# A change to a kernel

A Trainium2 kernel in raw Bass. Each change is traced through the code before it is run; then its result is given, and at the end why.

## The inputs

From the reference program:

~~~python
D_MODEL = 1024
BATCH = 1
SEQ = 1024
DEPTH = 2
DEC_BATCH = 8
DEC_SEQ = 1
PAST_LEN = 1024
PAGE_SIZE = 128
N_EVEN = (DEPTH + 1) // 2
N_ODD = DEPTH // 2
DH_A = 64
H_A = (D_MODEL // 2) // DH_A
H_IDX = 8
D_IDX = 64
TOPK_MAX = 256
QBLK = 128
NUM_BUCKETS = 32
MAX_DISTANCE = 128
H_R = 4
DV_R = (D_MODEL // 2) // H_R
DK_R = DV_R // 2
RET_CHUNK = 128
ROPE_BASE = 10000.0
D_INNER = 2 * D_MODEL
P_SSM = 64
NH_SSM = D_INNER // P_SSM
G_SSM = 8
HPG = NH_SSM // G_SSM
N_STATE = 128
CONV_W = 4
CONV_DIM = D_INNER + 2 * G_SSM * N_STATE
SSD_CHUNK = 128
D_FF = 4 * D_MODEL
EPS = 1e-6
EVEN_SIZES = (H_A * DH_A, H_A * DH_A, H_A * DH_A, H_IDX * D_IDX, D_IDX, H_IDX,
              H_R * DK_R, H_R * DK_R, H_R * DV_R, H_R * DV_R)
EVEN_IN = sum(EVEN_SIZES)
EVEN_OUT = H_A * DH_A + H_R * DV_R
ODD_SIZES = (D_INNER, CONV_DIM, NH_SSM)
ODD_IN = sum(ODD_SIZES)
kernel_name = 'dsa_retention_ssd_hybrid_step'
~~~

The reference program's inputs, by name, type and shape:

~~~text
x_prompt: float32 [1, 1024, 1024]
x_sample: float32 [8, 1, 1024]
cache_k: float32 [1, 80, 128, 8, 64]
cache_v: float32 [1, 80, 128, 8, 64]
cache_idx_k: float32 [1, 80, 128, 64]
state_ret: float32 [1, 8, 4, 64, 128]
state_conv: float32 [1, 8, 3, 4096]
state_ssm: float32 [1, 8, 32, 64, 128]
page_table: int32 [8, 8]
rel_bias: float32 [32, 8]
norm_mix: float32 [2, 1024]
norm_mlp: float32 [2, 1024]
norm_final: float32 [1024]
w_in_even: float32 [1, 1024, 3656]
w_out_even: float32 [1, 1024, 1024]
w_in_odd: float32 [1, 1024, 6176]
conv_w: float32 [1, 4, 4096]
conv_b: float32 [1, 4096]
dt_bias: float32 [1, 32]
a_log: float32 [1, 32]
d_skip: float32 [1, 32]
ssm_norm: float32 [1, 2048]
w_out_odd: float32 [1, 2048, 1024]
w_up: float32 [2, 1024, 4096]
w_down: float32 [2, 4096, 1024]
~~~

## The kernel

This version passes the check below. Parts that the changes do not touch are left out, as marked.

~~~python
from contextlib import ExitStack, contextmanager
import numpy as np
import concourse.bass as bass
from concourse import mybir
F32 = mybir.dt.float32
F32R = mybir.dt.float32r
I32 = mybir.dt.int32
BF16 = mybir.dt.bfloat16
U8 = mybir.dt.uint8
ALU = mybir.AluOpType
ACT = mybir.ActivationFunctionType
AX_X = mybir.AxisListType.X
P = 128
# ... lines 14 to 16 left out
NBLK = SEQ // P
NS = 8
# ... lines 19 to 23 left out
DH = 64
HA = 8
HIDX = 8
# ... lines 27 to 45 left out
    def __init__(self, sem, count=0):
        self.sem, self.count, self.reg = sem, count, None
# ... lines 48 to 109 left out
class Build:
# ... lines 111 to 117 left out
        self.psum = ctx.enter_context(nc.psum_tensor("psum", [P, 8, 512], F32))
# ... lines 119 to 128 left out
        self.act_base = self.top
# ... lines 130 to 142 left out
    def sem(self, name):
        self.names += 1
        sem = self.nc.alloc_semaphore(name=f"{name}_{self.names}")
        self.stage_sems.append(sem)
        return sem
# ... lines 148 to 155 left out
    def take(self, name, shape, dt=F32):
        n = 2 if dt == BF16 else 4
        for s in shape[1:]:
            n *= s
        self.names += 1
        t = self.nc.alloc_sbuf_tensor_at(f"{name}_{self.names}", shape, dt, offset=self.top)
        self.top += (n + 31) // 32 * 32
        assert self.top <= self.end, (name, self.top, self.end)
        return t
    def bank(self, n, rows=P, cols=512):
        return self.psum[0:rows, n, 0:cols]
    def load_weights(self, sp, u, par, src, width=P, held=False):
# ... lines 168 to 171 left out
    def split_high(self, act, u, par, width=P):
        act.wait_ge(self.s_w_loaded[par], u * 8 + (16 - 8 * par))
        act.wait_ge(self.s_tile, u * 3 + 3)
        self.nc.scalar.copy(self.wh[:, par, :, 0:width], self.wf[:, par, :, 0:width]).then_inc(self.s_w_high, 1)
# ... lines 176 to 200 left out
    def multiply_part(self, pe, u, par, high, low, ks):
        nc = self.nc
        for k in ks:
            for t in range(NT):
                for n, (w, a) in enumerate(((self.wh, high), (self.wh, low), (self.wl, high))):
# ... lines 206 to 211 left out
    def tile(self, par, t, rows=P):
        return self.psum[0:rows, 3 * par + t, 0:TT]
AHEAD = 2
def load_ahead(B, sp, w):
    for e in range(AHEAD):
        B.load_weights(sp, B.unit + e, (B.unit + e) % 2, w[e])
def high_ahead(B, act):
    for e in range(AHEAD):
        B.split_high(act, B.unit + e, (B.unit + e) % 2)
def low_ahead(B, pool):
    for e in range(AHEAD):
# ... lines 223 to 225 left out
def load_inputs(B):
    nc = B.nc
    mark = B.top
    B.x_base = B.top
    B.x = B.take("x_sb", [P, KT, TOK])
# ... lines 231 to 235 left out
    s_turned, s_kept = B.sem("block_turned"), B.sem("block_kept")
# ... lines 237 to 242 left out
    with nc.Block() as block:
        @block.sync
        def _(sp):
# ... lines 246 to 251 left out
            with nc.allow_non_contiguous_dma("norm gains, once"):
                for n, g in enumerate((B.i["norm_mix"][0], B.i["norm_mlp"][0], B.i["norm_mix"][1],
# ... lines 254 to 257 left out
        def _(act):
            for blk in range(NBLK + 1):
                w = cols(blk).stop - cols(blk).start
                act.wait_ge(s_kept, 2 * blk + 2)
# ... lines 262 to 276 left out
        def _(pe):
# ... lines 278 to 290 left out
            for n in range(2 * (NBLK + 1)):
# ... lines 292 to 294 left out
                elif n == 4:
                    pe.wait_ge(s_rows[1], 2 * 16)
                elif n == 8:
                    pe.wait_ge(s_rows[2], 5 * 16)
                if n >= 4:
                    pe.wait_ge(s_kept, n - 3)
# ... lines 301 to 306 left out
                ins.then_inc(s_turned, 1)
# ... lines 308 to 312 left out
        def _(dve):
            for n in range(2 * (NBLK + 1)):
                blk, half = n // 2, n % 2
                rows = P if blk < NBLK else NS
                dve.wait_ge(s_turned, n + 1)
                nc.vector.tensor_copy(
                    B.x[:, 4 * half:4 * half + 4, blk * P:blk * P + rows],
                    B.psum[:, n % 4, :].rearrange("p (j c) -> p j c", j=4)[:, :, 0:rows]).then_inc(s_kept, 1)
    B.top = x_end
    return mark
class Norm:
    SLOTS = 4
    def __init__(self, B, gain, width=P, keep=None):
        self.B, self.gain, self.width, self.keep = B, gain, width, keep
# ... lines 327 to 330 left out
        B.top = mark
# ... lines 332 to 343 left out
    def act(self, act):
        B, nc = self.B, self.B.nc
# ... lines 346 to 351 left out
        for k in range(KT):
            act.wait_ge(self.s_tmp, k + 1)
            nc.scalar.copy(B.hh[:, k, :], self.buf[:, k % self.SLOTS, :]).then_inc(self.s_high, 1)
    def pe(self, pe):
        self.multiply_first(pe)
    def multiply_first(self, pe):
        B, nc = self.B, self.B.nc
# ... lines 359 to 361 left out
        for k in range(KT):
            pe.wait_ge(self.s_high, k + 1)
            self.await_low(pe, k)
            for t in range(NT):
                out = B.psum[0:self.width, 3 * self.par + t, 0:TT]
                for n, (w, a) in enumerate(((B.wh, B.hh), (B.wh, B.hl), (B.wl, B.hh))):
# ... lines 368 to 372 left out
        B, nc = self.B, self.B.nc
# ... lines 374 to 388 left out
        B, nc = self.B, self.B.nc
        B.split_low(pool, self.u, self.par, self.width)
class Fold:
    def __init__(self, B, gain, pair):
        self.B, self.gain = B, gain
        self.high, self.low = pair if pair else (None, None)
        mark = B.top
        B.top = B.fold_base
# ... lines 397 to 399 left out
        B.top = mark
# ... lines 401 to 404 left out
        B, nc = self.B, self.B.nc
# ... lines 406 to 419 left out
        B = self.B
        dve.wait_ge(self.s_high, k + 1)
        B.nc.vector.scalar_tensor_tensor(out=self.low[:, k, :], in0=B.x[:, k, :], scalar=B.gains[:, self.gain, k:k + 1],
                                         in1=self.high[:, k, :].bitcast(F32), op0=ALU.mult,
                                         op1=ALU.subtract).then_inc(self.s_low, 1)
    def first_unit(self, pe, u, width=P):
        B, nc = self.B, self.B.nc
# ... lines 427 to 430 left out
        for k in range(KT):
            pe.wait_ge(self.s_high, k + 1)
            pe.wait_ge(self.s_low, k + 1)
            for t in range(NT):
                for n, (w, a) in enumerate(((B.wh, self.high), (B.wh, self.low), (B.wl, self.high))):
# ... lines 436 to 443 left out
        B, nc = self.B, self.B.nc
# ... lines 445 to 452 left out
        B, nc = self.B, self.B.nc
# ... lines 454 to 461 left out
class Mlp:
    GROUPS = 4
    def __init__(self, B, layer, norm, pair, U0, after=None):
        self.B, self.norm, self.U0, self.after = B, norm, U0, after
# ... lines 466 to 477 left out
        B = self.B
# ... lines 479 to 489 left out
        B, last = self.B, self.GROUPS - 1
# ... lines 491 to 499 left out
        B, norm, last = self.B, self.norm, self.GROUPS - 1
# ... lines 501 to 534 left out
    def act(self, act, kept=None, behind=None):
        B, nc, last = self.B, self.B.nc, self.GROUPS - 1
        def high(g, j, e):
            B.split_high(act, self.unit(g, j, e), self.par(e))
        def up(g, j, e, split=True):
            if split:
                high(g, j, e + 1)
            for t in range(NT):
# ... lines 543 to 547 left out
                nc.scalar.copy(self.uh[:, bass.ds(j * 2 + e, 1), tcols(t)].rearrange("p o c -> p (o c)"),
# ... lines 549 to 571 left out
        for k in range(KT):
            if k + 1 < KT:
                high(last, 0, 9 + k)
            elif behind is not None:
# ... lines 576 to 583 left out
        B, nc, last = self.B, self.B.nc, self.GROUPS - 1
# ... lines 585 to 617 left out
class Rows:
    def __init__(self, B, fold):
        self.B, self.fold = B, fold
        mark = B.top
        B.top = B.act_base
        self.rows = B.take("y_rows_sb", [P, NBLK + 1, D_MODEL])
        self.gain = B.take("final_gain_rows_sb", [P, D_MODEL])
        self.rstd = B.take("row_rstd_sb", [P, NBLK + 1])
        B.top = mark
        (self.s_turned, self.s_kept, self.s_sum, self.s_rstd, self.s_y, self.s_gain, self.s_out) = (B.sem(n) for n in (
            "x_tile_turned", "x_rows_kept", "row_squares_summed", "row_rstd", "y_rows", "final_gain_loaded", "y_stored"))
    def turn(self, pe, k, u):
        B, nc = self.B, self.B.nc
        pe.wait_ge(B.s_tile_free, u * 3 + 9)
        for half in range(2):
            n = 2 * k + half
            if n >= 2:
                pe.wait_ge(self.s_kept, n - 1)
# ... lines 636 to 638 left out
            ins.then_inc(self.s_turned, 1)
    def finish(self, pe):
        B, nc, fold = self.B, self.B.nc, self.fold
# ... lines 642 to 651 left out
        ins.then_inc(self.s_turned, 1)
    def kept(self, act, k):
        for half in range(2):
            act.wait_ge(self.s_turned, 2 * k + half + 1)
            self.B.nc.scalar.copy(self.rows[:, 4 * half:4 * half + 4, k * P:(k + 1) * P],
                                  self.B.psum[:, 6 + half, :].rearrange("p (j c) -> p j c", j=4)).then_inc(self.s_kept, 1)
    def act(self, act):
        B, nc = self.B, self.B.nc
        act.wait_ge(self.s_sum, 1)
        for rows, c in ((P, slice(0, NBLK)), (NS, slice(NBLK, NBLK + 1))):
# ... lines 662 to 664 left out
        for rows, c in ((P, slice(0, NBLK)), (NS, slice(NBLK, NBLK + 1))):
            nc.scalar.activation(self.rstd[0:rows, c], self.rstd[0:rows, c], ACT.Exp, scale=-0.5).then_inc(self.s_rstd, 1)
        act.wait_ge(self.s_turned, 2 * KT + 1)
        nc.scalar.copy(self.rows[0:NS, NBLK, :], B.psum[0:NS, 0:2, :].rearrange("p b c -> p (b c)")).then_inc(self.s_kept, 1)
    def dve(self, dve):
# ... lines 670 to 672 left out
        dve.wait_ge(self.s_kept, 2 * KT)
        for blk in range(NBLK + 1):
            rows = P if blk < NBLK else NS
            if blk == NBLK:
                dve.wait_ge(self.s_kept, 2 * KT + 1)
# ... lines 678 to 681 left out
        B = self.B
# ... lines 683 to 708 left out
class BiasLine:
    def __init__(self, B):
        self.B = B
# ... lines 712 to 715 left out
        B.bias_rows = B.nc.dram_tensor("bias_rows_scratch", (P, HA, 384), F32, kind="Internal").ap()
        self.s_in, self.s_bias, self.s_kept, self.s_line = (B.sem(x) for x in (
# ... lines 718 to 722 left out
        B, nc = self.B, self.B.nc
# ... lines 724 to 728 left out
    def dve(self, dve):
        B, nc = self.B, self.B.nc
        dve.wait_ge(self.s_bias, 1)
        nc.vector.tensor_scalar(self.line[:], B.psum[0:HA, 6, 0:384], DH ** 0.5, None, ALU.mult).then_inc(self.s_kept, 1)
        nc.vector.tensor_copy(B.bias_s[:, 0, :], B.psum[:, 7, 0:HA]).then_inc(self.s_kept, 1)
        nc.vector.tensor_copy(B.bias_s[0:NS, 1, :], B.psum[0:NS, 7, 64:64 + HA]).then_inc(self.s_kept, 1)
        dve.wait_ge(self.s_kept, 3)
    def store(self, act):
        act.wait_ge(self.s_kept, 1)
        act.dma_start(self.scratch, self.line[:]).then_inc(self.s_line, 16)
    def spread(self, act):
        act.wait_ge(self.s_line, 16)
        act.dma_start(self.B.bias_rows, bass.AP(tensor=self.scratch.tensor, offset=0,
# ... lines 742 to 744 left out
def indexer(B, norm):
    nc = B.nc
    B.retention_base = B.top
    B.scores_s = B.take("sample_scores_sb", [NS, KEYS_S + 7])
    B.pages = B.take("page_table_sb", [1, NS * PAGES], I32)
    B.flags = B.nc.alloc_sbuf_tensor_at("flags_sb", [P, 3 * 512 * 4], U8, offset=B.top)
    B.qkv_s = B.take("sample_qkv_rows_sb", [NS, 3, 512])
    B.bias_s = B.take("sample_bias_sb", [P, 2, HA])
    B.even_top = B.top
    B.future = B.take("future_sb", [P, P])
    B.scores = B.take("scores_sb", [P, SCORE_COLS])
# ... lines 756 to 774 left out
    s_turned, s_rows, s_w = B.sem("index_k_turned"), B.sem("index_k_rows"), B.sem("index_w_scaled")
# ... lines 776 to 789 left out
    with nc.Block() as block:
        @block.sync
        def _(sp):
# ... lines 793 to 803 left out
            for e in range(AHEAD):
# ... lines 805 to 810 left out
        def _(pool):
# ... lines 812 to 819 left out
            for e in range(AHEAD):
                B.split_low(pool, U0 + 5 + e, (U0 + 5 + e) % 2)
        @block.tensor
        def _(pe):
# ... lines 824 to 828 left out
            for n in range(NBLK + 1):
# ... lines 830 to 832 left out
                if n % 4 == 3 or n == NBLK:
                    ins.then_inc(s_turned, 1)
# ... lines 835 to 879 left out
        def _(act):
            norm.act(act)
            for e in range(1, 5):
# ... lines 883 to 885 left out
                if e >= 1:
                    for t in range(NT):
                        B.await_tile(act, U0 + e - 1, t)
                        nc.scalar.copy(iq[:, e - 1, tcols(t)], B.tile((U0 + e - 1) % 2, t)).then_inc(B.s_tile_free, 1)
# ... lines 890 to 893 left out
            for t in range(NT):
                B.await_tile(act, U0 + 4, t)
                nc.scalar.copy(ikw[0:DH + HIDX, tcols(t)], B.tile((U0 + 4) % 2, t, DH + HIDX)).then_inc(s_small.sem, 1)
                nc.scalar.copy(ik2[64:128, tcols(t)], B.tile((U0 + 4) % 2, t, DH)).then_inc(B.s_tile_free, 1)
# ... lines 898 to 901 left out
            for e in range(2):
                for par in range(2):
                    nc.scalar.copy(iqs[64 * e:64 * e + 64].rearrange("p b (h two) -> p two b h", two=2)[:, par, :, 16 * e:16 * e + 4],
# ... lines 905 to 920 left out
            for e in range(AHEAD):
# ... lines 922 to 931 left out
        def _(dve):
# ... lines 933 to 935 left out
            for n in range(3):
                dve.wait_ge(s_turned, n + 1)
# ... lines 938 to 974 left out
            for b in range(NS // 2):
# ... lines 976 to 980 left out
                for e, own in enumerate((ikw, ik2)):
# ... lines 982 to 992 left out
    B.top = mark
class Threshold:
    BITS = 31
    def __init__(self, B, chains, place):
        self.B, self.chains = B, chains
# ... lines 998 to 1005 left out
        for S in chains:
# ... lines 1007 to 1018 left out
    def counts(self, dve, compare):
        for c, S in enumerate(self.chains):
# ... lines 1021 to 1037 left out
        S = self.chains[c]
        rows, n = S.shape
# ... lines 1040 to 1042 left out
        self.s.up(dve.tensor_tensor_scan(rank, self.B.ones[0:rows, 0:1].to_broadcast([rows, n]), tie,
                                         self.extra[0:rows, c:c + 1], ALU.mult, ALU.add))
        self.settled(dve)
        self.s.up(dve.scalar_tensor_tensor(out=rank, in0=rank, scalar=0.0, in1=tie, op0=ALU.is_gt, op1=ALU.mult))
        self.settled(dve)
        self.s.up(dve.scalar_tensor_tensor(out=S, in0=S, scalar=self.at(c), in1=rank, op0=ALU.is_lt, op1=ALU.add))
        self.settled(dve)
class Samples:
    HALF = 4
# ... lines 1052 to 1059 stand in the diff
    def __init__(self, B):
        self.B = B
        self.s_key = [B.sem(f"key_pages_loaded_{n}") for n in range(self.KRING)]
        self.s_value = [B.sem(f"value_pages_loaded_{n}") for n in range(self.VRING)]
        self.s_qb = [B.sem("q_spread_even"), B.sem("q_spread_odd")]
        (self.s_q, self.s_mul, self.s_prod, self.s_red) = (B.sem(x) for x in (
            "q_stored", "k_times_q", "k_times_q_halved", "page_logits"))
        (self.s_mt, self.s_owned, self.s_ob, self.s_own, self.s_logit, self.s_pmax, self.s_mxt, self.s_dmax, self.s_mb,
# ... lines 1068 to 1071 left out
        self.s_taken, self.s_kept, self.s_col, self.s_colk, self.s_att, self.s_high = (B.sem(x) for x in (
# ... lines 1073 to 1075 left out
        B.top = (B.end - 6400) // 64 * 64
# ... lines 1077 to 1089 left out
        B.top = mark
    def take_ring(self):
        B = self.B
        self.kept = {}
        slots = [B.w_base + 4 * 2 * KT * P * a for a in range(2)]
        slots += [base + 4 * (4 * TOK + a * self.HALF * 512) for base in (B.act_base, B.hl_base) for a in range(2)]
        self.slots = [B.nc.alloc_sbuf_tensor_at(f"value_pages_{r}_sb", [P, self.HALF, 512], F32, offset=o)
                      for r, o in enumerate(slots)]
# ... lines 1098 to 1106 left out
    def number(self, eng, p):
        if eng is not self.B.nc.sync or p < self.KEPT:
# ... lines 1109 to 1146 left out
        B, nc = self.B, self.B.nc
# ... lines 1148 to 1165 left out
    def probs_act(self, act):
        act.wait_ge(self.s_sub, 2)
        flat = self.logit[:].rearrange("p b g h -> p (b g h)")
        self.B.nc.scalar.activation(flat, flat, ACT.Exp).then_inc(self.s_exp, 1)
        self.B.nc.scalar.activation(self.pown[:], self.pown[:], ACT.Exp).then_inc(self.s_exp, 1)
    def probs_dve(self, dve, n):
        B, nc = self.B, self.B.nc
# ... lines 1173 to 1180 left out
        if n == 2:
            prod = self.bias[0:NS].rearrange("p b g h -> p (b g h)")
            step(nc.vector.tensor_tensor(prod, B.qkv_s[:, 0, :], B.qkv_s[:, 1, :], ALU.mult))
# ... lines 1184 to 1236 left out
    def load_values(self, eng, m):
        if m >= self.VRING:
            eng.wait_ge(self.s_taken, m - self.VRING + 1)
        self.load_pages(eng, "cache_v", self.place(m), m, self.s_value[m % self.VRING])
# ... lines 1241 to 1247 left out
        B, nc = self.B, self.B.nc
# ... lines 1249 to 1261 left out
    def to_columns(self, pe, b):
        B, nc = self.B, self.B.nc
        pe.wait_ge(self.s_kept, b + 1)
# ... lines 1265 to 1268 left out
    def values_dve(self, dve, q):
        B, nc = self.B, self.B.nc
        for b in range(NS):
            if q == self.last_at(b) + 2:
# ... lines 1273 to 1275 left out
                nc.vector.tensor_tensor(self.own_cols[:, b % 2, :].rearrange("p (g d) -> p g d", g=HA),
                                        B.psum[:, self.bank(b), :].rearrange("p (g d) -> p g d", g=HA),
                                        self.pick[:].unsqueeze(2).to_broadcast([P, HA, DH]), ALU.mult).then_inc(self.s_kept, 1)
# ... lines 1279 to 1293 left out
    def values_act(self, act, q):
        if q == self.last_at(NS - 1) + 6:
            act.wait_ge(self.s_att, 2)
            self.B.nc.scalar.copy(self.B.hh[:, 0:4, SEQ:TOK], self.att[:]).then_inc(self.s_high, 1)
def project_and_choose(B, smp):
    nc = B.nc
    B.qkv = B.take("qkv_sb", [P, 12, TOK])
    mark = B.top
    stage = B.take("stage_sb", [P, 2, TOK])
    smp.take_ring()
# ... lines 1304 to 1306 left out
    B.r_scratch = nc.dram_tensor("retention_scratch", (12, P, TOK), F32, kind="Internal").ap()
# ... lines 1308 to 1310 left out
    B.s_spill = s_spill = [B.sem("unit_spilled_even"), B.sem("unit_spilled_odd")]
# ... lines 1312 to 1314 left out
    with nc.Block() as block:
        @block.sync
        def _(sp):
            for u in range(UNITS):
                if u >= AHEAD:
                    B.load_weights(sp, U0 + u, par(u), w_qkv[u] if u < 12 else w_r[u - 12])
                if 0 <= u - smp.FIRST < smp.HALVES:
                    smp.load_keys(sp, u - smp.FIRST)
        @block.gpsimd
        def _(pool):
            for u in range(UNITS):
                if u >= AHEAD:
                    B.split_low(pool, U0 + u, par(u))
                if 0 <= u - smp.FIRST < smp.HALVES:
                    smp.multiply_keys(pool, u - smp.FIRST)
# ... lines 1330 to 1335 left out
        def _(act):
            for u in range(UNITS):
                if AHEAD <= u + 1 < UNITS:
                    B.split_high(act, U0 + u + 1, par(u + 1))
                if u >= 14:
                    act.wait_ge(s_spill[u % 2], 16 * ((u - 12) // 2))
                for t in range(NT):
                    B.await_tile(act, U0 + u, t)
                    out = B.qkv[:, u, tcols(t)] if u < 12 else stage[:, u % 2, tcols(t)]
                    nc.scalar.copy(out, B.tile(par(u), t)).then_inc(B.s_tile_free, 1)
                if u == 3:
                    smp.store_q(act, U0 + u)
                if u >= 12:
                    act.wait_ge(B.s_tile_free, (U0 + u) * 3 + 9)
                    act.dma_start(B.r_scratch[u - 12], stage[:, u % 2, :]).then_inc(s_spill[u % 2], 16)
            act.wait_ge(smp.s_q, 64)
        @block.vector
        def _(dve):
            chosen.start(dve)
            m = 0
            for n in range(chosen.BITS + 1):
                chosen.bit(dve, n)
                while m < smp.HALVES and 3 * m + 26 <= 2 * n:
                    smp.sum_keys(dve, m)
                    m += 1
            chosen.surplus(dve)
            for c in range(len(chains)):
                chosen.mark(dve, c)
                if c % 2:
                    smp.sum_keys(dve, m)
                    m += 1
            for m in range(m, smp.HALVES):
                smp.sum_keys(dve, m)
    B.unit += UNITS
    B.top = mark
def keys_and_values(B, smp):
    nc = B.nc
# ... lines 1373 to 1411 stand in the diff
                ins.then_inc(s_turned, 1)
# ... lines 1413 to 1439 stand in the diff
    def __init__(self, B):
        self.B = B
        tile = TOK * 4
        self.qk = B.nc.alloc_sbuf_tensor_at("rotated_sb", [P, 4, TOK], F32, offset=B.act_base + 4 * tile)[:]
        self.sw = B.nc.alloc_sbuf_tensor_at("halves_or_values_sb", [P, 4, TOK], F32, offset=B.act_base + (KT + 4) * tile)[:]
        self.cs = B.nc.alloc_sbuf_tensor_at("cos_sin_sb", [P, 2, TOK], F32, offset=B.w_base)
        self.s_load, self.s_swap, self.s_tab, self.s_turn, self.s_values = (B.sem(x) for x in (
            "parts_loaded", "halves_swapped", "tables_loaded", "rotated", "values_loaded"))
    def load(self, sp, smp):
        B = self.B
        sp.wait_ge(smp.s_taken, smp.HALVES)
        sp.dma_start(self.qk, B.r_scratch[0:4].rearrange("k p c -> p k c")).then_inc(self.s_load, 16)
        for e, name in enumerate(("cos", "sin")):
# ... lines 1453 to 1476 left out
def attend(B, smp):
    nc = B.nc
    mark = B.top
    B.rotary = rotary = Rotary(B)
    spare = B.qkv[:, 8:12, :].rearrange("p k c -> p (k c)")
    logit = spare[:, 0:3072].rearrange("p (s c) -> p s c", s=3)
    more = B.nc.alloc_sbuf_tensor_at("probs_turned_sb", [P, 2, 1024], F32, offset=B.w_base + 2 * 4 * 2 * KT * P)
# ... lines 1484 to 1492 left out
    smp.own_cols = B.take("own_columns_sb", [P, 2, 512])
# ... lines 1494 to 1497 left out
    (s_mask, s_near, s_dot, s_far, s_log, s_prob, s_turned, s_pt, s_pv, s_rden, s_o, s_hi, s_lo) = (
        B.sem(x) for x in ("mask_scaled", "near_mask", "logit_products", "far_logits", "logits", "probs", "probs_turned",
                           "probs_copied", "values_weighted", "sum_inverse", "att", "att_high", "att_low"))
# ... lines 1501 to 1517 left out
        if spread_after(n) is not None:
            spread_place[spread_after(n)] = turned
            turned += 1
    spread_place[NBLK - 1] = turned
    def turn_bank(k):
        return 4 + k % 2
    def copied(n):
        return place[n, len(pieces(n)) - 1] + 1
# ... lines 1526 to 1531 stand in the diff
            sp.wait_ge(B.s_v, 48)
            sp.wait_ge(rotary.s_values, 16)
        @block.gpsimd
        def _(pool):
            def scale_mask(i):
                nc.gpsimd.tensor_scalar(mask(i), mask(i), -BIG, None, ALU.mult).then_inc(s_mask, 1)
            def near_mask(n):
                i, h = seq[n]
# ... lines 1540 to 1561 left out
        def _(pe):
            def dot_pair(q):
# ... lines 1564 to 1571 left out
                if i == 4 and q % PAIRS == 0:
                    pe.wait_ge(smp.s_colk, NS - 1)
# ... lines 1574 to 1583 left out
            def turn(n):
                pe.wait_ge(s_prob, n + 1)
                for m, part in enumerate(pieces(n)):
# ... lines 1587 to 1589 left out
                    for j in part:
                        ins = nc.tensor.transpose(B.psum[:, turn_bank(k), (j % 4) * P:(j % 4 + 1) * P],
                                                  logit[:, n % 3, j * P:(j + 1) * P], B.ident[:])
                    ins.then_inc(s_turned, 1)
            def weigh(q):
# ... lines 1595 to 1599 left out
                for j in range(i + 1):
                    for e in range(2):
                        ins = nc.tensor.matmul(B.psum[64 * e:64 * e + 64, OUT, c], B.vn[:, j, (h + e) * DH:(h + e + 1) * DH],
                                               pt[(2 * q + e) % 3][:, j * P:(j + 1) * P], start=j == 0, stop=j == i)
                ins.then_inc(s_pv, 1)
            def spread_inverse(i):
# ... lines 1606 to 1612 left out
                ins.then_inc(s_turned, 1)
            dot_pair(0)
            for q in range(Q):
# ... lines 1616 to 1623 left out
                smp.values_pe(pe, q)
# ... lines 1625 to 1627 left out
        def _(dve):
            def logits(n):
# ... lines 1630 to 1636 left out
                if n >= 3:
                    dve.wait_ge(s_turned, copied(n - 3))
# ... lines 1639 to 1648 left out
            def inverse(i):
                dve.wait_ge(s_prob, HA * (i + 1))
                if i >= 1:
                    dve.wait_ge(s_turned, spread_place[i - 1] + 1)
# ... lines 1653 to 1659 left out
            for n in range(N):
# ... lines 1661 to 1665 left out
                if n % 2 == 1:
                    smp.values_dve(dve, n // 2)
# ... lines 1668 to 1674 left out
        def _(act):
# ... lines 1676 to 1683 left out
            def copy_turned(n):
                if n >= 3:
                    act.wait_ge(s_pv, (n - 3) // 2 + 1)
                for m, part in enumerate(pieces(n)):
                    k = place[n, m]
                    act.wait_ge(s_turned, k + 1)
                    nc.scalar.copy(pt[n % 3][:, part[0] * P:(part[-1] + 1) * P],
                                   B.psum[:, turn_bank(k), 0:len(part) * P]).then_inc(s_pt, 1)
            def copy_spread(i):
                k = spread_place[i]
                act.wait_ge(s_turned, k + 1)
                if i >= 1:
                    act.wait_ge(s_o, i)
# ... lines 1697 to 1702 stand in the diff
                prob(n)
                if n >= 1:
                    copy_turned(n - 1)
                    if spread_after(n - 1) is not None:
                        copy_spread(spread_after(n - 1))
                if n % 2 == 1:
                    smp.values_act(act, n // 2)
                if h == 4 and i >= 1:
# ... lines 1711 to 1714 left out
    B.top = mark
def retention(B, w_next):
# ... lines 1717 to 1739 left out
    s_turned, s_kept, s_qd = B.sem("kv_turned"), B.sem("kv_rows"), B.sem("q_decayed")
# ... lines 1741 to 1744 left out
    with nc.Block() as block:
# ... lines 1746 to 1762 left out
        def _(act):
            for n in range(NBLK + 1):
                act.wait_ge(s_turned, 2 * n + 1)
                if n < NBLK:
                    nc.scalar.copy(vrow[:, n, :], B.psum[:, 2 * (n % 4), :]).then_inc(s_kept, 1)
                else:
                    nc.scalar.copy(srow[:, 256:768], B.psum[0:NS, 2 * (n % 4), :]).then_inc(s_kept, 1)
                    act.wait_ge(s_turned, 2 * n + 2)
                    nc.scalar.copy(srow[:, 0:256], B.psum[0:NS, 2 * (n % 4) + 1, 0:256]).then_inc(s_kept, 1)
            for n in range(NBLK):
                act.wait_ge(s_o, n + 1)
                nc.scalar.copy(by_parity(o[:, :, n * P:(n + 1) * P]), pairs(2)).then_inc(s_okept, 1)
# ... lines 1775 to 1780 left out
        def _(pool):
# ... lines 1782 to 1784 left out
            pool.wait_ge(s_kept, NBLK + 2)
# ... lines 1786 to 1789 left out
        def _(dve):
            dve.wait_ge(s_tab, 16 * 4)
            for n in range(NBLK):
                dve.wait_ge(s_turned, 2 * n + 2)
# ... lines 1794 to 1827 left out
        def _(pe):
            for n in range(NBLK + 1):
                w = P if n < NBLK else NS
                if n >= 4:
                    pe.wait_ge(s_kept, n - 3)
# ... lines 1833 to 1835 left out
                ins.then_inc(s_turned, 1)
                for j in range(2):
                    ins = nc.tensor.transpose(B.psum[0:w, 2 * (n % 4) + 1, j * P:(j + 1) * P], qk[:, 2 + j, n * P:n * P + w], B.ident[:])
                ins.then_inc(s_turned, 1)
            rows_of = lambda h: slice(64 * (h % 2), 64 * (h % 2) + 64)
            def scores(n):
                if n >= 2:
                    pe.wait_ge(s_scd, n - 1)
                for h in range(HR):
                    ins = nc.tensor.matmul(B.psum[:, 4 * (n % 2) + h % 2, h // 2 * P:(h // 2 + 1) * P], qk[rows_of(h), 2 + h // 2, n * P:(n + 1) * P],
                                           qk[rows_of(h), h // 2, n * P:(n + 1) * P], start=True, stop=True)
                ins.then_inc(s_sc, 1)
            def chunk_state(n):
                if n >= 2:
                    pe.wait_ge(s_state, 2 * n - 2)
                for h in range(HR):
                    ins = nc.tensor.matmul(B.psum[rows_of(h), 6 + n % 2, h // 2 * P:(h // 2 + 1) * P],
                                           kdec[:, n, h * DKR:(h + 1) * DKR], vrow[:, n, h * P:(h + 1) * P], start=True, stop=True)
                ins.then_inc(s_st, 1)
            def chunk_out(n):
# ... lines 1856 to 1862 left out
                for c in range(HR // 2):
                    for h in (2 * c, 2 * c + 1):
                        ins = nc.tensor.matmul(out(h), vrow[:, n, h * P:(h + 1) * P], scd[:, n % 2, h, :], start=True, stop=n == 0)
                    for h in (2 * c, 2 * c + 1) if n >= 1 else ():
                        ins = nc.tensor.matmul(out(h), state[rows_of(h), (n - 1) % 2, h // 2, :], qdb[rows_of(h), n, h // 2, :],
                                               start=False, stop=True)
                ins.then_inc(s_o, 1)
            pe.wait_ge(s_kept, NBLK + 2)
# ... lines 1871 to 1878 left out
            for b in range(NS):
                if b == 4:
                    pe.wait_ge(s_okept, NBLK)
                for h in range(HR):
                    c0 = (b % 2) * 256 + (h // 2) * P
                    ins = nc.tensor.matmul(B.psum[rows_of(h), b // 2, c0:c0 + P], kd[:, b, h * DKR:(h + 1) * DKR],
# ... lines 1885 to 1887 left out
            for b in range(NS):
                if b % 4 == 0:
                    pe.wait_ge(s_new, 2 + b // 2)
                for h in range(HR):
                    ins = nc.tensor.matmul(B.psum[:, 4 + h % 2, (h // 2) * NS + b:(h // 2) * NS + b + 1], st[rows_of(h), b, h // 2, :],
                                           qk[rows_of(h), h // 2, SEQ + b:SEQ + b + 1], start=True, stop=True)
# ... lines 1894 to 1902 left out
    with nc.Block() as block:
        @block.sync
        def _(sp):
            for e in range(AHEAD, 2 * AHEAD):
# ... lines 1907 to 1910 left out
        def _(pe):
# ... lines 1912 to 1928 left out
            pe.wait_ge(B.s_w_high, B.unit + AHEAD)
            pe.wait_ge(B.s_w_low, B.unit + AHEAD + 2)
            pe.wait_ge(B.s_tile_free, B.unit * 3 + 6)
            first = B.unit % 2
            for e in sorted(range(AHEAD), key=lambda e: (first + e) % 2):
# ... lines 1934 to 1954 left out
        def _(act):
# ... lines 1956 to 1967 left out
            for h in range(HR):
                act.wait_ge(s_on, h + 1)
                nc.scalar.copy(B.hh[:, 4 + h, :], o[:, h, :]).then_inc(s_hi, 1)
# ... lines 1971 to 1976 left out
    B.top = mark
class ProjectAdd:
    def __init__(self, B, w, U0, after):
        self.B, self.w, self.U0, self.after = B, w, U0, after
        self.s_x = B.sem("x_rest_loaded")
    X_FIRST = 4
    def sync(self, sp):
        B, U0 = self.B, self.U0
        sp.dma_start(B.x[:, self.X_FIRST:, :], B.x_scratch[:, self.X_FIRST:, :]).then_inc(self.s_x, 16)
        for k in range(2 * AHEAD, KT):
            B.load_weights(sp, U0 + k, (U0 + k) % 2, self.w[k])
    def pool(self, pool):
        B, U0 = self.B, self.U0
        for k in range(1, KT + 1):
            if k >= AHEAD:
                B.split_low(pool, U0 + k, (U0 + k) % 2)
            self.after.pool_tile(pool, k - 1)
    def act(self, act):
        B, U0 = self.B, self.U0
        for k in range(KT):
            if k + 1 >= AHEAD:
                B.split_high(act, U0 + k + 1, (U0 + k + 1) % 2)
            self.after.act_tile(act, k, U0 + k)
    def pe(self, pe):
        B, U0 = self.B, self.U0
        for e in range(AHEAD):
# ... lines 2003 to 2007 left out
        B, U0 = self.B, self.U0
# ... lines 2009 to 2016 left out
def layer_tail(B, layer, projected, norm, pair, after=None, rows=None, steps=None):
# ... lines 2018 to 2059 left out
class Steps:
    POOL_K = (0, 2, 4, 6)
    def __init__(self, B, fold, u):
        self.B, self.fold, self.u, self.par = B, fold, u, u % 2
        B.cw = B.take("conv_weights_sb", [P, 32, CW + 1])
        B.nw = B.take("ssm_norm_sb", [P, 16])
        B.dskip = B.take("d_skip_sb", [P, NH])
# ... lines 2067 to 2069 left out
        (self.s_raw, self.s_bias, self.s_soft, self.s_soft_done, self.s_turned, self.s_rows, self.s_values, self.s_ready,
# ... lines 2071 to 2079 left out
        B.acs_scratch = B.nc.dram_tensor("decay_sum_scratch", (NH, SEQ), F32, kind="Internal").ap()
    def take_lasting(self):
        B, HC = self.B, NBLK * NH
        B.dt = B.take("dt_rows_sb", [P, HC])
        B.acs = B.take("decay_sum_rows_sb", [P, HC])
        B.dend = B.take("decay_to_end_sb", [P, HC])
        B.etot = B.take("chunk_decay_sb", [P, HC])
        B.chs = B.take("sample_channel_values_sb", [P, 16, 2 * NS + 1])
    def take_passing(self, top):
        B, HC = self.B, NBLK * NH
        mark = B.top
        B.top = top
# ... lines 2092 to 2098 left out
        B.top = mark
    def await_low(self, eng, k):
        if k in self.POOL_K:
            eng.wait_ge(self.s_low_pool, self.POOL_K.index(k) + 1)
        else:
            eng.wait_ge(self.s_low_dve, k + 1 - sum(p <= k for p in self.POOL_K))
    def load_small(self, sp):
        B, nc = self.B, self.B.nc
        with nc.allow_non_contiguous_dma("small per-head and per-channel values, once"):
            for n, name in enumerate(("dt_bias", "a_log", "d_skip")):
# ... lines 2109 to 2115 left out
        B, u = self.B, self.u
# ... lines 2117 to 2132 left out
        B = self.B
# ... lines 2134 to 2148 left out
        B = self.B
# ... lines 2150 to 2152 left out
    def second_unit(self, pe):
        B, nc, u, par = self.B, self.B.nc, self.u + 2, self.par
# ... lines 2155 to 2157 left out
        for k in range(KT):
            pe.wait_ge(self.s_high, k + 1)
            self.await_low(pe, k)
            for t in range(NT):
                for n, (w, a) in enumerate(((B.wh, B.hh), (B.wh, B.hl), (B.wl, B.hh))):
# ... lines 2163 to 2167 left out
        B, nc = self.B, self.B.nc
# ... lines 2169 to 2173 left out
    def turn_steps(self, pe):
        B, nc = self.B, self.B.nc
# ... lines 2176 to 2179 left out
        ins.then_inc(self.s_turned, 1)
    def sum_steps(self, pe):
        B, nc, HC = self.B, self.B.nc, NBLK * NH
# ... lines 2183 to 2194 left out
    def act_high(self, act, k):
        B = self.B
        act.wait_ge(self.s_normed, k + 1)
        B.nc.scalar.copy(B.hh[:, k, :], B.x[:, k, :]).then_inc(self.s_high, 1)
    def act_softplus(self, act):
        B, nc, sm = self.B, self.B.nc, self.sm
# ... lines 2201 to 2211 left out
        B, nc = self.B, self.B.nc
# ... lines 2213 to 2219 left out
        B, nc, fold = self.B, self.B.nc, self.fold
# ... lines 2221 to 2243 left out
        B, nc = self.B, self.B.nc
# ... lines 2245 to 2260 left out
    def dve_rows(self, dve):
        B, nc, HC = self.B, self.B.nc, NBLK * NH
        dve.wait_ge(self.s_turned, 1)
# ... lines 2264 to 2266 left out
        B, nc, HC = self.B, self.B.nc, NBLK * NH
# ... lines 2268 to 2277 left out
        B, nc = self.B, self.B.nc
# ... lines 2279 to 2282 left out
def mamba_groups(B, nxt, steps):
# ... lines 2284 to 2290 left out
    steps.hrow_base = B.top
# ... lines 2292 to 2295 left out
    rows = B.take("x_b_rows_sb", [P, 2, 384])
# ... lines 2297 to 2304 left out
    B.top = steps.small_top
    B.hist = B.take("conv_history_sb", [P, 32, NS * (CW - 1)])
# ... lines 2307 to 2311 left out
    B.top = early
    steps.raw = B.take("dt_raw_sb", [NH, TOK])
    B.top = steps.hrow_base
    steps.hrow = B.take("history_rows_sb", [NS * (CW - 1), CONV_DIM])
# ... lines 2316 to 2346 left out
    def rounds(eng, opening, part, *tallies):
        opening()
        if tallies:
            with counted(eng, G - 1, *tallies) as g:
                part(g, g + 1)
        else:
            with eng.Fori(0, G - 1) as g:
                part(g, g + 1)
        part(G - 1, None)
    def rounds_ahead(eng, opening, part, ahead):
        opening()
        with eng.Fori(0, G - 2) as g:
            part(g, g + 1, True)
        part(G - 2, G - 1, False)
        ahead(eng)
        part(G - 1, None, False)
    first_next = U0 + 6 * G
    with nc.Block() as block:
        @block.sync
        def _(sp):
# ... lines 2367 to 2377 left out
            def part(g, nx, more):
                if g is not None:
                    sp.wait_ge(S["chunk_y"], g * NBLK)
                    B.hold(sp)
                    sp.dma_start(bc[:], bass.AP(tensor=B.acs_scratch.tensor, offset=g * (HPG * SEQ),
# ... lines 2383 to 2409 left out
            def ahead(sp):
                for e in range(AHEAD):
                    nxt.load_unit(sp, e)
            rounds_ahead(sp, opening, part, ahead)
        @block.gpsimd
        def _(pool):
# ... lines 2416 to 2453 left out
            def part(g, nx, more):
# ... lines 2455 to 2520 left out
            def ahead(pool):
                for e in range(AHEAD):
                    B.split_low(pool, first_next + e, (first_next + e) % 2)
            rounds_ahead(pool, opening, part, ahead)
# ... lines 2525 to 2527 left out
        def _(pe):
# ... lines 2529 to 2653 left out
            def part(g, nx):
# ... lines 2655 to 2679 left out
        def _(act):
            def evacuate(nx, e, t, bank=0):
                B.await_tile(act, unit(nx, e), t)
                ps = B.psum[:, bank + t, 0:TT]
                if e < 4:
                    nc.scalar.copy(pre[:, e, PAD + t * TT:PAD + (t + 1) * TT], ps).then_inc(B.s_tile_free, 1)
# ... lines 2686 to 2698 left out
            def slot(g, k):
                if k == 0:
                    decays(g, 0)
                if k < NBLK:
# ... lines 2703 to 2709 left out
                    nc.scalar.copy(rows[:, n % 2, :], B.psum[:, 3, 0:384]).then_inc(S["rows_copied"], 1)
# ... lines 2711 to 2746 left out
            def part(g, nx, more):
# ... lines 2748 to 2805 left out
        def _(dve):
# ... lines 2807 to 2915 left out
            def part(g, nx):
# ... lines 2917 to 2958 left out
class ProjectOdd:
# ... lines 2960 to 2997 left out
    def await_low(self, eng, k):
        if k in self.POOL_K:
            eng.wait_ge(self.s_low_pool, self.POOL_K.index(k) + 1)
# ... lines 3001 to 3009 left out
    def make_high(self, act, k):
# ... lines 3011 to 3014 left out
        self.B.nc.scalar.copy(self.high[k // KT][:, k % KT, :], self.source(k)).then_inc(self.s_high, 1)
# ... lines 3016 to 3044 left out
    def add(self, dve, n, t, bank):
# ... lines 3046 to 3050 left out
        else:
            dve.wait_ge(B.s_tile_free, (self.U0 + self.OUT.index(k)) * 3 + t + 7)
# ... lines 3053 to 3134 left out
def build(nc, ins, outs):
    with ExitStack() as ctx:
# ... lines 3137 to 3143 left out
        smp = Samples(B)
# ... lines 3145 to 3189 left out
~~~

## The check

Each version is built for the chip and then run in the instruction-level simulator with its race detector on. The run must end, and the outputs must be finite and agree with the reference within bounds. A version can fail by a data race, a semaphore race, a deadlock, NaN or inf, wrong values, a read of memory that it has not written, or a refusal by the build. The simulator fills memory that was never written with NaN and refuses most reads of bytes that still belong to an earlier tile.

## Change 1, to the kernel above

~~~diff
--- before.py
+++ after.py
@@ -1052,8 +1052,8 @@
     HALVES = NS * PAGES // HALF
     KRING = 3
     VRING = 6
-    AHEAD = 5
-    AHEAD_ACT = 3
+    AHEAD = 3
+    AHEAD_ACT = 2
     FIRST = 7
     BANKS = (1, 7, 3)
     KEPT = 20
@@ -1373,39 +1373,45 @@
     B.vn = B.take("v_rows_sb", [P, NBLK, 512])
     B.bias = B.take("bias_sb", [P, HA, 2 * P])
     mark = B.top
-    KEPT = 4
-    kn = B.take("k_rows_sb", [P, KEPT, 512])
+    kn = B.nc.alloc_sbuf_tensor_at("k_rows_sb", [P, NBLK, 512], F32, offset=B.act_base)
     s_biast = B.sem("bias_tiles_loaded")
-    s_turned, s_kept = B.sem("rows_turned"), B.sem("rows_kept")
-    s_k, B.s_v = [B.sem(f"k_stored_{e}") for e in range(KEPT)], B.sem("v_stored")
-    s_v = B.s_v
+    s_turned, s_by_dve, s_by_act = B.sem("rows_turned"), B.sem("rows_kept_by_vector"), B.sem("rows_kept_by_scalar")
+    B.s_k, B.s_v = B.sem("k_stored"), B.sem("v_stored")
     steps = [(part, NBLK) for part in range(3)] + [(part, b) for part in (1, 2) for b in range(NBLK)]
+    SCALAR = (3, 4, 5, 6, 8, 9, 11, 12, 14, 17)
+    VECTOR = tuple(n for n in range(len(steps)) if n not in SCALAR)
+    def await_kept(eng, n):
+        if n in SCALAR:
+            eng.wait_ge(s_by_act, SCALAR.index(n) + 1)
+        else:
+            eng.wait_ge(s_by_dve, VECTOR.index(n) + 1)
+    def rows_of(n):
+        part, b = steps[n]
+        if b == NBLK:
+            return B.qkv_s[:, part, :], NS
+        return (kn if part == 1 else B.vn)[:, b, :], P
+    def await_place(eng, n):
+        mine = SCALAR if n in SCALAR else VECTOR
+        if n == min(m for m in mine if steps[m][0] == 2 and steps[m][1] < NBLK):
+            for e in range(2):
+                eng.wait_ge(B.s_spill[e], 16 * 6)
     with nc.Block() as block:
         @block.sync
         def _(sp):
             sp.dma_start(B.bias[:], bass.AP(tensor=B.bias_rows.tensor, offset=P - 1,
                                             ap=[[HA * 384 - 1, P], [384, HA], [1, 2 * P]])).then_inc(s_biast, 16)
-            smp.load_values(sp, 3)
-            for n, (part, b) in enumerate(steps):
-                if part == 1 and b < NBLK:
-                    sp.wait_ge(s_kept, n + 1)
-                    if b == NBLK - 2:
-                        smp.load_values(sp, 4)
-                    sp.dma_start(B.o["k_prompt"][0, 0, b * P:(b + 1) * P].rearrange("p h d -> p (h d)"),
-                                 kn[:, b % KEPT, :]).then_inc(s_k[b % KEPT], 16)
-            sp.wait_ge(s_kept, len(steps))
-            sp.dma_start(B.o["v_prompt"][0, 0].rearrange("(n p) h d -> p n (h d)", p=P), B.vn[:]).then_inc(s_v, 16)
-            sp.dma_start(B.o["k_sample"][0].rearrange("b o h d -> (b o) (h d)"), B.qkv_s[:, 1, :]).then_inc(s_v, 16)
-            sp.dma_start(B.o["v_sample"][0].rearrange("b o h d -> (b o) (h d)"), B.qkv_s[:, 2, :]).then_inc(s_v, 16)
+            smp.load_values(sp, 2)
+            for b in range(NBLK):
+                await_kept(sp, 3 + b)
+                sp.dma_start(B.o["k_prompt"][0, 0, b * P:(b + 1) * P].rearrange("p h d -> p (h d)"),
+                             kn[:, b, :]).then_inc(B.s_k, 16)
             sp.wait_ge(s_biast, 16)
-            for e in range(KEPT):
-                sp.wait_ge(s_k[e], 16 * NBLK // KEPT)
         @block.tensor
         def _(pe):
             for n, (part, b) in enumerate(steps):
                 w = P if b < NBLK else NS
                 if n >= 4:
-                    pe.wait_ge(s_kept, n - 3)
+                    await_kept(pe, n - 4)
                 for j in range(4):
                     ins = nc.tensor.transpose(B.psum[0:w, 4 + n % 4, j * P:(j + 1) * P],
                                               B.qkv[:, 4 * part + j, b * P:b * P + w], B.ident[:])
@@ -1413,27 +1419,26 @@
                 smp.probs_pe(pe, n)
         @block.vector
         def _(dve):
-            for n, (part, b) in enumerate(steps):
-                dve.wait_ge(s_turned, n + 1)
-                if b == NBLK:
-                    out, rows = B.qkv_s[:, part, :], NS
-                elif part == 1:
-                    out, rows = kn[:, b % KEPT, :], P
-                    if b >= KEPT:
-                        dve.wait_ge(s_k[b % KEPT], 16 * (b // KEPT))
-                else:
-                    if b == 0:
-                        for e in range(2):
-                            dve.wait_ge(B.s_spill[e], 16 * 6)
-                    out, rows = B.vn[:, b, :], P
-                nc.vector.tensor_copy(out, B.psum[0:rows, 4 + n % 4, :]).then_inc(s_kept, 1)
-                dve.wait_ge(s_kept, n + 1)
+            for n in range(len(steps)):
+                if n in VECTOR:
+                    out, rows = rows_of(n)
+                    dve.wait_ge(s_turned, n + 1)
+                    await_place(dve, n)
+                    nc.vector.tensor_copy(out, B.psum[0:rows, 4 + n % 4, :]).then_inc(s_by_dve, 1)
+                    dve.wait_ge(s_by_dve, VECTOR.index(n) + 1)
                 smp.probs_dve(dve, n)
         @block.scalar
         def _(act):
-            for m in range(smp.AHEAD_ACT):
-                smp.load_values(act, m)
-            smp.probs_act(act)
+            for n in range(len(steps)):
+                if n in SCALAR:
+                    out, rows = rows_of(n)
+                    act.wait_ge(s_turned, n + 1)
+                    await_place(act, n)
+                    nc.scalar.copy(out, B.psum[0:rows, 4 + n % 4, :]).then_inc(s_by_act, 1)
+                if n in (5, 8):
+                    smp.load_values(act, 0 if n == 5 else 1)
+                if n == 12:
+                    smp.probs_act(act)
     B.top = mark
 class Rotary:
     FROM = 5 * HA // 2
@@ -1526,6 +1531,9 @@
     with nc.Block() as block:
         @block.sync
         def _(sp):
+            sp.dma_start(B.o["v_prompt"][0, 0].rearrange("(n p) h d -> p n (h d)", p=P), B.vn[:]).then_inc(B.s_v, 16)
+            sp.dma_start(B.o["k_sample"][0].rearrange("b o h d -> (b o) (h d)"), B.qkv_s[:, 1, :]).then_inc(B.s_v, 16)
+            sp.dma_start(B.o["v_sample"][0].rearrange("b o h d -> (b o) (h d)"), B.qkv_s[:, 2, :]).then_inc(B.s_v, 16)
             for m in range(smp.AHEAD, smp.HALVES):
                 smp.load_values(sp, m)
             rotary.load(sp, smp)
@@ -1697,6 +1705,8 @@
                 nc.scalar.copy(spread[:], B.psum[:, turn_bank(k), :]).then_inc(s_pt, 1)
             def high(i):
                 act.wait_ge(s_o, i + 1)
+                if i == 0:
+                    act.wait_ge(B.s_k, 16 * NBLK)
                 nc.scalar.copy(B.hh[:, 0:4, i * P:(i + 1) * P], att[:].rearrange("p (k c) -> p k c", k=4)).then_inc(s_hi, 1)
             for n in range(N):
                 i, h = seq[n]
~~~

### Trace

1. The hunks in order.
 - Constants: `AHEAD` 5→3, `AHEAD_ACT` 3→2.
 - `keys_and_values`: `kn` becomes eight row blocks at `B.act_base`. The one `s_kept` splits into `s_by_dve` and `s_by_act`. The four `s_k` become one `B.s_k`. Copies are split by `SCALAR`/`VECTOR`, with `await_kept`, `rows_of` and `await_place` as helpers.
 - Same function, sync: `load_values(sp, 2)`, then eight key stores. The three `s_v` stores leave, with the final `s_k` waits.
 - PE waits on `await_kept(pe, n - 4)`. DVE copies `VECTOR` only. ACT copies `SCALAR`, loads halves 0 and 1 at n=5 and 8, and runs `probs_act` at n=12.
 - `attend`, sync: the three `s_v` stores come first. `high(0)` waits for `B.s_k` at 16·8.

2. Step table. `steps` has 19 entries: n=0,1,2 are the sample rows, n=3..10 key blocks 0..7, n=11..18 value blocks 0..7. `VECTOR` is (0,1,2,7,10,13,15,16,18), nine entries, and `SCALAR` has ten, so each n is copied once. `BATCH` is 1 but `DEC_BATCH` is 8, giving `NS` 8 and TOK 1032.

3. Does `kn` meet a page slot? It spans 8·512·4 = 16384 bytes from `act_base`. The ring slots there start at 4·4·1032 = 16512, and `Rotary.qk` at `act_base + 4 * tile` = 16512. There are 128 bytes between them, so neither meets `kn`.

4. Who used `act_base` earlier? The previous block's matmuls read the high activations. Its ACT loop awaits every tile through u=UNITS-1, and then `act.wait_ge(B.s_tile_free, (U0 + u) * 3 + 9)`, so those matmuls are done before ACT leaves that block. The first `kn` write is in the next block.

5. Who overwrites `kn` while its stores run? `high(i)` writes `B.hh[:, 0:4, ...]`, overlapping `kn`. For i=0, ACT waits for 128. Exactly eight DMAs add 16 each, so 128 means all have landed. The DMA page's warning about a shared semaphore concerns intermediate values, and nothing waits on one here. `values_act` also writes those tiles' columns 1024..1031: k=0..2 overlap `kn`, while k=3 starts at float 4120, past 4096. It runs on ACT only at `last_at(NS - 1) + 6`; the body of `last_at` is left out, but the last sample's pages are taken late, while `high` is reached from i=1.

6. Key stores. For b=0, `await_kept(sp, 3)` waits `s_by_act`≥1. For b=4, n=7 is `VECTOR.index` 3, so `s_by_dve`≥4. For b=7, n=10 gives `s_by_dve`≥5. Each semaphore has one incrementing engine, whose queue the Trainium skill's PSUM page calls strict FIFO, and increments are attached to the copies. Each count identifies its copy.

7. PSUM banks 4..7. PE n=4 rewrites bank 4 after copy 0 (`s_by_dve`≥1); n=11 rewrites bank 7 after copy 7 (≥4); n=18 rewrites bank 6 after copy 14 (`s_by_act`≥9). When ACT and DVE copy together, could they share a bank? Two such n differ by at least 4, and the later transpose waits for the earlier copy. These reads cannot collide. The banks of `probs_pe` are left out, and its place in the PE loop is unchanged.

8. The value rows and the spill. `await_place` picks n=11 for ACT and n=13 for DVE; `steps[2]` is excluded by b<NBLK. Each waits for both `s_spill` at 96, matching six stores per parity. Both writers are therefore past the stage reads before touching `B.vn`.

9. Could `probs_act` at n=12 close a cycle? It blocks on `s_sub`≥2. Before it, ACT has done copies through 12. By the copy waits alone PE can then reach n=17: n=15 needs copy 11, n=16 needs 12, n=17 needs DVE 13. Only n=18 needs ACT's copy 14. The copy waits thus let DVE pass n=17 without the exponentials.
 In reverse, if `probs_dve` waits for `s_exp` after the copy at n=7 or 10, PE still reaches n=12, which needs only ACT's copy 8. A cycle could come from an exponential wait on DVE before copy 7 or before `s_sub` is raised, a PE wait at or before n=12, or `s_sub` produced only at n=18. Those lines are left out. The one shown, n==2, starts the own-key products, so the chain begins early.

10. Are the sample rows ready? Copies 0, 1 and 2 remain on DVE, followed by `dve.wait_ge(s_by_dve, ...)` before `probs_dve(dve, n)`. The product at n=2 reads rows 0 and 1 with counts 1 and 2 already met.

11. Page loads. Halves 0 and 1 are on ACT, 2 on sync, and `range(smp.AHEAD, smp.HALVES)` starts at 3: no gap or duplicate. Halves 0..5 use six distinct slots and semaphores. Slots 0 and 1 occupy `w_base` up to 16384, where the turned probabilities begin. Halves 3 and 4 now load in `attend`, ahead of `rotary.load`, which waits for `s_taken`. In `number`, p<20 still takes its branch for sync; the remainder is left out.

12. Moved stores. The old sync waited for all 19 copies before storing `vn`; that wait went. PE's last wait covers copy 14, DVE waits for 18, and no printed wait covers ACT's copy 17. The `vn` store now relies on the block boundary between `keys_and_values` and `attend`. The Trainium skill does not say what a block's end drains. The two functions are separate `nc.Block()` contexts, and the work was moved across that boundary. No printed line shows copy 17 outrunning it, so this remains a risk, not a finding.
 After the stores, `sp.wait_ge(B.s_v, 48)` still closes three times 16. No printed write in `attend` touches the `vn` or `qkv_s` source rows.

13. Operand legality. ACT reads fp32 PSUM and writes fp32 SBUF at partition 0, which its engine allows. `alloc_sbuf_tensor_at` is a form already used here, and dropping `kn` from the stack lowers the top.

14. Weighing. The counts, banks and bytes close. The riskiest new access is the overwrite of `kn` by `high(0)`, closed by `act.wait_ge(B.s_k, 16 * NBLK)`. Residual risks are copy 17 at the block's end, then an unseen probability wait that could hang. The forecast is that the version passes.

Verdict before the run: it passes the check (chance of passing: 75 in 100).

### Result

The version passed the check. It also gave the right result on a Trainium2 chip.

## Why change 1 passed

A near version failed with a data race:

~~~text
RaceCondition: Single-core race (core 0)
WRITE(v_rows_sb_149_3816) without proper synchronization with prior op READ(stage_sb_139_1779) that updates unit_spilled_even_142 to 96, but this WRITE only waited on unit_spilled_even_142 >= 80. The prior op is SDMA packets on HWDGE queue of Activation (qActDynamicHW) engines 0,1,2,3,4,5,6,7,8,9,10,11,12,13,14,15 (#16 on engine 0).
[cut]
~~~

From that version to this one:

~~~diff
--- before.py
+++ after.py
@@ -1392,5 +1392,6 @@
         return (kn if part == 1 else B.vn)[:, b, :], P
     def await_place(eng, n):
-        if steps[n] == (2, 0) or (n in SCALAR and n == min(m for m in SCALAR if steps[m][0] == 2)):
+        mine = SCALAR if n in SCALAR else VECTOR
+        if n == min(m for m in mine if steps[m][0] == 2 and steps[m][1] < NBLK):
             for e in range(2):
                 eng.wait_ge(B.s_spill[e], 16 * 6)
~~~

The easiest place to break was the first value-row write on each engine. `B.vn` is taken after `B.top = mark` gave back `stage`, and the stores `act.dma_start(B.r_scratch[u - 12], stage[:, u % 2, :])` may still be reading it. The earlier block's last wait on even `s_spill` comes at u=22 and is 16·5 = 80, while six even stores raise it to 96.

The old copy loop ran on DVE alone, so one wait at b == 0 covered every later row. With two writers, each needs its own or a traced chain to the other's. `mine` picks n=11 on ACT and n=13 on DVE, and both then wait for `16 * 6` on both semaphores.

The near version's condition was true only at n=11, which is in `SCALAR`, so DVE never waited. Its copy 13 follows transpose 13, which awaits copy 9, so ACT's wait at n=11 did not order it. The message matches: a write of `v_rows_sb` against a read of `stage_sb`, with 80 waited for and 96 needed. The write is likely copy 13, because copy 15 follows transpose 15, which awaits copy 11.

The rule comes from the message and agrees with the Trainium skill's DMA page: only the full completion count shows that a DMA is done.

The trace in hindsight. Step 8 decided it: it found n=11 and n=13, the value 96, and six stores per parity. Step 14 ranked the overwrite of `kn` by `high(0)` as the riskiest access, while the near version's run shows that the spill wait in step 8 was the one that had failed. The simulator pass settles, for the checker, the doubt in step 12 about copy 17 at the block boundary and the possible exponential-wait cycle in step 9. The right result on the chip adds one run without harm. Step 5 on `last_at` and step 9 on the probability waits rested on left-out lines, and step 12 on what a block's end drains, which neither the printed code nor the Trainium skill states.

To carry over. When copies that one engine made are split over two engines, check that each engine's first write into reused memory has its own wait for the earlier DMA's full count, or a traced chain to such a wait.
